# Hybrid layer step: linear attention, windowed attention, state-space scan, gated output

A Trainium2 kernel in Tile, and a series of changes to it. Each change is traced through the code, then its result is given.

Input blocks of 256 columns (320 for the block with the sample tile) are normalised, transposed and split into F32R high and low parts, and `dense` forms each projection from three matmul terms in PSUM. The work runs in phases for gated linear attention (`G`), windowed attention, the state-space scan (`S`) and the output projection with its gate (`C`). Each `Phase` maps its tags to places inside shared SBUF boxes, and calls of one tag rotate over its places. `Order` fixes the sequence in which instructions are emitted: dense units come from one list in order, and generator chains are stepped when their named marks are done. Tile then derives the waits between engines and the release of pool slots from the accesses in that sequence, while the PSUM pools `psF`, `psT`, `psM` and `psU` use 2, 2, 3 and 1 slots.

## The inputs

The reference program's inputs, by name, type and shape:

~~~text
x_prompt: float32 [1, 2048, 1024]
x_sample: float32 [8, 8, 1024]
state_ssm: float32 [1, 8, 8, 64, 64]
state_conv: float32 [1, 8, 3, 768]
state_gla: float32 [1, 8, 4, 32, 64]
cache_swa_k: float32 [1, 8, 128, 2, 64]
cache_swa_v: float32 [1, 8, 128, 2, 64]
p_prompt: float32 [1, 1, 2048, 256]
p_sample: float32 [1, 8, 8, 256]
rel_bias: float32 [32, 4]
norm_w: float32 [1, 1024]
w_in: float32 [1, 1024, 2840]
conv_w: float32 [1, 4, 768]
conv_b: float32 [1, 768]
dt_bias: float32 [1, 8]
a_log: float32 [1, 8]
d_skip: float32 [1, 8]
ssd_norm_w: float32 [1, 512]
gla_w_gk: float32 [1, 16, 128]
gla_b_gk: float32 [1, 128]
gla_norm_w: float32 [1, 64]
q_norm_w: float32 [1, 64]
k_norm_w: float32 [1, 64]
attn_sinks: float32 [1, 4]
w_out: float32 [1, 1024, 1024]
w_pe: float32 [1, 256, 1024]
w_pg: float32 [1, 1024, 1024]
~~~

## The kernel

This version passes the check below. Parts that the changes do not touch are left out, as marked.

~~~python
from contextlib import ExitStack
from functools import partial
import concourse.bass as bass
import concourse.tile as tile
from concourse import mybir
from concourse._compat import with_exitstack
F32 = mybir.dt.float32
F32R = mybir.dt.float32r
I32 = mybir.dt.int32
BF16 = mybir.dt.bfloat16
AF = mybir.ActivationFunctionType
ALU = mybir.AluOpType
AX = mybir.AxisListType
PSUM = bass.MemoryType.PSUM
EPS = 1e-6
NEG = -3.0e38
def bc(ap, pos, n):
    l = [list(e) for e in ap.ap]
    l.insert(pos, [0, n])
    return bass.AP(tensor=ap.tensor, offset=ap.offset, ap=l)
def dram(ap, off, dims):
    return bass.AP(tensor=ap.tensor, offset=ap.offset + off, ap=[list(d) for d in dims])
class Cols(int):
    def __new__(cls, n, cap):
        o = int.__new__(cls, n)
        o.cap = cap
        return o
class Box:
    def __init__(self, pool, tag, size):
        self.pool, self.tag, self.words, self.owner = pool, tag, size // 4, None
    def take(self, owner, words, dtype, key):
        if self.owner is not owner:
            self.owner, self.off, self.dtype = owner, 0, dtype
            self.t = self.pool.tile([128, self.words], dtype, tag=self.tag, name=f"{self.tag}_{owner.name}")
        assert dtype == self.dtype and self.off + words <= self.words, (key, self.tag, self.off + words, self.words)
        self.off += words
        return self.t[:, self.off - words:self.off]
class Phase:
    def __init__(self, name, boxes, plan):
        self.name, self.boxes, self.slots = name, boxes, {}
        self.plan = {k: p.split() for part in plan.split(";") for ks, p in [part.split(":")] for k in ks.split()}
    def tile(self, shape, dtype, tag=None, name=None, cap=0):
        key = tag or name
        places = self.plan[key]
        n = size = 1
        for d in shape[1:]:
            n *= int(d)
            size *= getattr(d, "cap", d)
        if dtype == BF16:
            n, size = n // 2, size // 2
        words = (max(size, cap) + 7) // 8 * 8
        s = self.slots.setdefault(key, [0, {}])
        i = s[0] % len(places)
        s[0] += 1
        if i not in s[1]:
            s[1][i] = (self.boxes[places[i]].take(self, words, F32R if dtype == F32R else F32, key), words)
        ap, room = s[1][i]
        assert words <= room, (key, words, room)
        ap = ap[0:shape[0], 0:n]
        if dtype == BF16:
            ap = ap.bitcast(dtype)
        if len(shape) > 2:
            names = "abcdef"[:len(shape) - 1]
            ap = ap.rearrange("p (%s) -> p %s" % (" ".join(names), " ".join(names)),
                              **{c: int(d) for c, d in zip(names[1:], shape[2:])})
        return ap
class Order:
    def __init__(self):
        self.now, self.done, self.dense, self.chains = 0.0, {}, [], []
    def mark(self, key, lat=0.0):
        self.done[key] = self.now + lat
    def unit(self, cost, fn, *needs):
        self.dense.append((cost, fn, needs))
    def chain(self, gen, ready=0.0):
        self.chains.append([gen, ready, 0.0, ()])
    def due(self, needs, ready=0.0):
        for k in needs:
            if k not in self.done:
                return None
            ready = max(ready, self.done[k])
        return ready
    def step(self, c):
        self.now += c[2]
        try:
            cost, lat, *needs = next(c[0])
            c[1:] = [self.now + lat, cost, needs]
        except StopIteration:
            self.chains.remove(c)
    def run(self):
        dense = self.dense[::-1]
        while dense or self.chains:
# ... lines 92 to 95 left out
            if ready:
                self.step(ready[0])
            elif d is not None and d <= self.now:
                cost, fn, _ = dense.pop()
                self.now += cost
# ... lines 101 to 106 left out
def hybrid_step(ctx: ExitStack, tc: tile.TileContext, I, C, O):
# ... lines 108 to 110 left out
    PE, V, A, G, SP = nc.tensor, nc.vector, nc.scalar, nc.gpsimd, nc.sync
    SEQ = I["x_prompt"].shape[1]
    NT = SEQ // 128
    NB = SEQ // 256
    SB = min(1, NB - 1)
    x_p = I["x_prompt"].rearrange("b s d -> (b s) d")
    x_s = I["x_sample"].rearrange("b t d -> (b t) d")
    p_p = I["p_prompt"].rearrange("l b s d -> (l b s) d")
    p_s = I["p_sample"].rearrange("l b t d -> (l b t) d")
    w_in = I["w_in"].rearrange("l k c -> (l k) c")
    D_IN = w_in.shape[1]
    y_p = O["y_prompt"].rearrange("b s d -> (b s) d")
    y_s = O["y_sample"].rearrange("b t d -> (b t) d")
    def tiles_of(b):
        l = [(2 * b, 0, 128), (2 * b + 1, 128, 128)]
        if b == SB:
            l.append((NT, 256, 64))
        return l
    def ncols(b):
        return Cols(320 if b == SB else 256, 320)
    const = ctx.enter_context(tc.tile_pool(name="const", bufs=1))
    wp = ctx.enter_context(tc.tile_pool(name="wp", bufs=6))
    stg = ctx.enter_context(tc.tile_pool(name="stg", bufs=2))
    up = ctx.enter_context(tc.tile_pool(name="up", bufs=2))
    wpB = ctx.enter_context(tc.tile_pool(name="wpB", bufs=4))
    room = ctx.enter_context(tc.tile_pool(name="room", bufs=1))
# ... lines 137 to 143 left out
    psF = ctx.enter_context(tc.tile_pool(name="psF", bufs=2, space=PSUM))
    psT = ctx.enter_context(tc.tile_pool(name="psT", bufs=2, space=PSUM))
    psM = ctx.enter_context(tc.tile_pool(name="psM", bufs=3, space=PSUM))
    psU = ctx.enter_context(tc.tile_pool(name="psU", bufs=1, space=PSUM))
    def mps(shape, name):
        return psM.tile(shape, F32, tag="m", name=name)
    def cload(src, shape, name, dt=F32):
        t = const.tile(shape, dt, name=name)
        SP.dma_start(out=t, in_=src)
        return t
    def mm(out, lhsT, rhs, start=True, stop=True):
        PE.matmul(out, lhsT=lhsT, rhs=rhs, start=start, stop=stop)
    def tr(out, in_, idn):
        PE.transpose(out, in_, idn)
# ... lines 158 to 161 left out
    def split(src3, hi, lo, scale=1.0):
        nk, ncol = hi.shape[1], hi.shape[2]
        hk = max(1, 1024 // ncol)
        for k0 in range(0, nk, hk):
            k1 = min(nk, k0 + hk)
            raw = stg.tile([128, hk, ncol], F32, tag="raw", name="raw")
            rw = raw[:, 0:k1 - k0]
            for ps, cs, ks, s in src3(k0, k1):
                SP.dma_start(out=raw[ps, ks, cs], in_=s)
            A.activation(out=hi[:, k0:k1], in_=rw, func=AF.Copy, scale=scale)
            if scale == 1.0:
# ... lines 173 to 176 left out
    def wsrc(w, ld, groups):
        def f(k0, k1):
            return [(slice(0, 128), slice(d, d + n), slice(0, k1 - k0),
                     dram(w, k0 * 128 * ld + c, [[ld, 128], [128 * ld, k1 - k0], [1, n]])) for d, c, n in groups]
        return f
    def wslot(src3, scale=1.0, pool=None):
        hi = (pool or wp).tile([128, 8, 256], F32R, tag="w", name="whi")
        lo = (pool or wp).tile([128, 8, 256], F32R, tag="w", name="wlo")
        split(src3, hi, lo, scale)
        return hi, lo
    def wcols(c0, n=256):
        return wsrc(w_in, D_IN, [(0, c0, n)])
    mhalf = const.tile([128, 8], F32, name="mhalf")
    V.memset(mhalf, -0.5)
    epst = const.tile([128, 1], F32, name="epst")
# ... lines 192 to 194 left out
    dt_all = const.tile([128, NT + 1, 8], F32, name="dt_all")
    V.memset(dt_all, 0.0)
    dtb = cload(dram(I["dt_bias"], 0, [[0, 128], [1, 8]]), [128, 8], "dtb")
    def dense(ps, pairs):
        n = len(pairs)
        for i, (lh, ll, rh, rl) in enumerate(pairs):
            mm(ps, lh, rh, i == 0, False)
            mm(ps, lh, rl, False, False)
            mm(ps, ll, rh, False, i == n - 1)
    def dense_F(ps, w, m, uh, ul):
        hi, lo = w
        s = slice(m * 128, m * 128 + 128)
        dense(ps, [(hi[:, k, s], lo[:, k, s], uh[:, k, :], ul[:, k, :]) for k in range(8)])
    def dense_T(ps, w, uh, ul, c0, rows):
        hi, lo = w
        dense(ps, [(uh[:, k, c0:c0 + rows], ul[:, k, c0:c0 + rows], hi[:, k, :], lo[:, k, :]) for k in range(8)])
    gk = g2 = Phase("G", boxes, """wgh:X0; wgl:X1; xt:X7 X8; nwr jk:X6; tv sgn:X3;
        oneh negm relb sg0 qbs attsz kTs:X2; bgk gnw:X5; ss s2 rs:X6 X6; attz00 attz01 qbd0 kTm0:X9; sq:X9;
        q k:X4 X4; glT rmask bd64:X4; v:X5 X5 X5 X5 X5; gl:X5 X5 X5 X5 X5 X5; Sg:X5 X5; wgk:X5;
        attz10 attz11 qbd1:B0; kTm1 S0g:B1; yg:B1 B1; ab g bt eb ke kd:B2 B3""")
    us, loaded, w_nxt = {}, {}, {}
    def load_x(b, i):
        tt, c0, rows = tiles_of(b)[i]
        xt = g2.tile([128, 1024], F32, tag="xt", name="xt")
        SP.dma_start(out=xt[:rows], in_=x_s if tt == NT else x_p[128 * tt:128 * tt + 128])
        if tt == 0:
            SP.dma_start(out=nwr, in_=dram(I["norm_w"], 0, [[0, 128], [1, 1024]]))
        jk = gk.tile([128, 1024], BF16, tag="jk", name="jk")
        ss = g2.tile([128, 1], F32, tag="ss", name="ss")
        A.activation(out=jk[:rows], in_=xt[:rows], func=AF.Square, scale=1.0 / 32.0, accum_out=ss[:rows])
        s2 = g2.tile([128, 1], F32, tag="s2", name="s2")
        G.tensor_scalar(out=s2[:rows], in0=ss[:rows], scalar1=EPS, scalar2=None, op0=ALU.add)
        rs = g2.tile([128, 1], F32, tag="rs", name="rs")
        G.tensor_tensor(out=rs[:rows], in0=s2[:rows], in1=mhalf[:rows, 0:1], op=ALU.pow)
        V.scalar_tensor_tensor(out=xt[:rows], in0=xt[:rows], scalar=rs[:rows, 0:1], in1=nwr[:rows],
                               op0=ALU.mult, op1=ALU.mult)
        loaded[b, i] = xt
    def prep_chain():
        for b in range(NB):
# ... lines 234 to 236 left out
            uh = up.tile([128, 8, n], F32R, tag="uh", name="uh")
            ul = up.tile([128, 8, n], F32R, tag="ul", name="ul")
            for i, (tt, c0, rows) in enumerate(tiles_of(b)):
# ... lines 240 to 242 left out
                for q in range(2):
                    yield 0.45, (6.0 if i == 2 and q == 0 else 1.2)
                    pt = psU.tile([128, 4, 128], F32, tag="u", name="pt")
# ... lines 246 to 253 left out
            od.mark(("u", "G", b), 1.3)
# ... lines 255 to 259 left out
    def used(k):
        od.mark(("U", k))
        k += 2
        if NB <= k < 3 * NB:
            b = k % NB
            uh = up.tile([128, 8, ncols(b)], F32R, tag="uh", name="uh")
            ul = up.tile([128, 8, ncols(b)], F32R, tag="ul", name="ul")
# ... lines 267 to 270 left out
    nwr = gk.tile([128, 1024], F32, name="nwr")
# ... lines 272 to 276 left out
    wg_h = gk.tile([128, 8, 280], F32R, name="wgh")
    wg_l = gk.tile([128, 8, 280], F32R, name="wgl")
# ... lines 279 to 281 left out
    wgk = gk.tile([16, 128], F32, name="wgk")
    SP.dma_start(out=wgk, in_=I["gla_w_gk"].rearrange("l r c -> (l r) c"))
    bgk = gk.tile([128, 1], F32, name="bgk")
    SP.dma_start(out=bgk, in_=dram(I["gla_b_gk"], 0, [[1, 128], [1, 1]]))
    gnw = gk.tile([128, 1], F32, name="gnw")
    for j in range(2):
        SP.dma_start(out=gnw[64 * j:64 * j + 64], in_=dram(I["gla_norm_w"], 0, [[1, 64], [1, 1]]))
    rmask = gk.tile([128, 320], F32, name="rmask")
    SP.dma_start(out=rmask, in_=C["rmask"])
    bd64 = gk.tile([128, 128], F32, name="bd64")
    SP.dma_start(out=bd64, in_=C["bd64"])
    sel8 = const.tile([64, 8], F32, name="sel8")
    SP.dma_start(out=sel8, in_=C["sel8"])
    att_z2 = [[gk.tile([128, 4, 128], F32, name=f"attz{j}{i}") for i in range(2)] for j in range(2)]
    att_s = gk.tile([64, 4, 64], F32, name="attsz")
    qbd2 = [gk.tile([128, 4, 4, 64], F32, name=f"qbd{j}") for j in range(2)]
    qbs = gk.tile([128, 4, 64], F32, name="qbs")
    kTm2 = [gk.tile([128, 2, 2, 128], F32, name=f"kTm{j}") for j in range(2)]
    for t in att_z2[0] + qbd2[:1] + kTm2[:1] + [att_s, qbs] + att_z2[1] + qbd2[1:] + kTm2[1:]:
        G.memset(t, 0.0)
    S_prev = gk.tile([128, 64], F32, name="S0g")
    G.memset(S_prev, 0.0)
    sg0 = gk.tile([128, 8, 64], F32, name="sg0")
    SP.dma_start(out=sg0, in_=dram(I["state_gla"], 0, [[64, 128], [128 * 64, 8], [1, 64]]))
    tv_d = tc.dram_tile([4, 128, 384], F32, name="tvd")
    def bias_chain():
        relb = gk.tile([32, 4], F32, name="relb")
        SP.dma_start(out=relb, in_=I["rel_bias"])
        oneh = gk.tile([32, 384], F32, name="oneh")
        SP.dma_start(out=oneh, in_=C["onehot"])
        negm = gk.tile([128, 384], F32, name="negm")
        SP.dma_start(out=negm, in_=C["negmask"])
        tv = gk.tile([128, 4, 384], F32, name="tv")
# ... lines 315 to 323 left out
    def u_q(b):
        pq = psF.tile([128, ncols(b)], F32, tag="f", name="pq")
        dense_F(pq, w_qk, 0, *us["G", b])
        qs[b] = g2.tile([128, ncols(b)], F32, tag="q", name="q")
        A.activation(out=qs[b], in_=pq, func=AF.Copy, scale=float(32 ** -0.5))
    def u_k(b):
        pk_ = psF.tile([128, ncols(b)], F32, tag="f", name="pk_")
        dense_F(pk_, w_qk, 1, *us["G", b])
        ks[b] = g2.tile([128, ncols(b)], F32, tag="k", name="k")
        V.tensor_copy(ks[b], pk_)
    def u_t(b, i):
        tt, c0, rows = tiles_of(b)[i]
        pT = psT.tile([128, 280], F32, tag="t", name="pT")
        dense_T(pT[:rows], w_g, *us["G", b], c0, rows)
        vt = g2.tile([128, 256], F32, tag="v", name="vt")
        A.activation(out=vt[:rows], in_=pT[:rows, 0:256], func=AF.Copy)
        g = g2.tile([128, 16], F32, tag="gl", name="gl")
# ... lines 341 to 343 left out
        gls.setdefault(b, []).append(g)
        if i == len(tiles_of(b)) - 1:
            od.mark(("T", b), 0.5)
            used(b)
# ... lines 348 to 351 left out
    def fcost(b):
        return 3.3 if b == SB else 2.62
    for b in range(NB):
        old = [("A", b - 2), ("B", b - 2)] if b >= 2 else []
        od.unit(fcost(b), partial(u_q, b), ("u", "G", b), *old)
        od.unit(fcost(b), partial(u_k, b))
        for i in range(len(tiles_of(b))):
            od.unit(2.85, partial(u_t, b, i))
    def gla_a(b):
# ... lines 361 to 367 left out
        glT = gk.tile([16, n], F32, tag="glT", name="glT")
        V.tensor_copy(glT, ptl)
        yield 0.43, 0.5
        py = mps([128, n], "py")
        mm(py, wgk, glT)
        ab = g2.tile([128, n], F32, tag="ab", name="ab")
        A.activation(out=ab, in_=py, func=AF.Abs, bias=bgk[:, 0:1])
        g = g2.tile([128, n], F32, tag="g", name="g")
# ... lines 376 to 379 left out
        bt = g2.tile([128, n], F32, tag="bt", name="bt")
        V.tensor_tensor_scan(out=bt, data0=rmask[:, :n], data1=g, initial=0.0, op0=ALU.mult, op1=ALU.add)
        eb = g2.tile([128, n], F32, tag="eb", name="eb")
        A.activation(out=eb, in_=bt, func=AF.Exp, scale=1.0 / 16.0)
        ke = g2.tile([128, n], F32, tag="ke", name="ke")
        A.activation(out=ke, in_=bt, func=AF.Exp, scale=-1.0 / 16.0)
        kd = g2.tile([128, n], F32, tag="kd", name="kd")
# ... lines 387 to 404 left out
    def gla_b(b):
# ... lines 406 to 416 left out
        if n > 256:
            kTs = gk.tile([64, 128], F32, name="kTs")
# ... lines 419 to 421 left out
        for i, (tt, c0, rows) in enumerate(tl):
            pa = mps([128, 4, 64], "pa")
            if rows == 64:
                mm(pa[0:64], ke[:, c0:c0 + 64], qbs)
                at = att_s
                V.copy_predicated(out=at, mask=bc(stri.bitcast(I32)[:, :], 1, 4), data=pa[0:64])
            else:
                at = att_z[i]
                for c in range(2):
                    s = slice(64 * c, 64 * c + 64)
                    mm(pa[s], ke[:, c0 + 64 * c:c0 + 64 * c + 64], qbd[:, 2 * i + c])
                for c in range(2):
                    s = slice(64 * c, 64 * c + 64)
                    V.copy_predicated(out=at[s, :, s], mask=bc(tri.bitcast(I32)[s, s], 1, 4), data=pa[s])
            atts.append(at)
        yield 0.8, 0.0
# ... lines 438 to 441 left out
        Sg = g2.tile([128, 4, 64], F32, tag="Sg", name="Sg")
        Ss = [S_last[0]]
        for c in range(4):
            V.scalar_tensor_tensor(out=Sg[:, c], in0=Ss[c], scalar=eb[:, 64 * c + 63:64 * c + 64], in1=pu[:, c],
                                   op0=ALU.mult, op1=ALU.add)
            Ss.append(Sg[:, c])
        S_last[0] = Sg[:, 3]
        yield 2.5, 1.5
        yg = g2.tile([128, 2, n], F32, tag="yg", name="yg")
# ... lines 451 to 471 left out
        for po, c0, w in parts:
            sq = g2.tile([128, 2, 256], F32, tag="sq", name="sq")[:, :, 0:w]
# ... lines 474 to 482 left out
        if n > 256:
            sgn = gk.tile([128, 8, 64], F32, name="sgn")
            pU = mps([128, 8, 64], "pU")
            for h in range(4):
                ve = g2.tile([64, 8, 64], F32, tag="sq", name="ve")
# ... lines 488 to 501 left out
    def every(step):
        for b in range(NB):
            yield from step(b)
# ... lines 505 to 511 left out
    def w_setup():
        if wc:
            return
        bias = k1.tile([128, 4, 256], F32, name="bias")
# ... lines 516 to 518 left out
        bias_s = k1.tile([128, 136], F32, name="bias_s")
# ... lines 520 to 523 left out
        sink = k1.tile([128, 4], F32, name="sink")
        SP.dma_start(out=sink, in_=dram(I["attn_sinks"], 0, [[0, 128], [1, 4]]))
        sink_s = k1.tile([128, 1], F32, name="sink_s")
        for e in range(4):
            SP.dma_start(out=sink_s[32 * e:32 * e + 32], in_=dram(I["attn_sinks"], 0, [[1, 4], [0, 8], [1, 1]]))
        qnw = k1.tile([128, 1], F32, name="qnw")
        knw = k1.tile([128, 1], F32, name="knw")
# ... lines 531 to 535 left out
    def w_setup2():
        if "knr" in wc:
            return
        knr = k1.tile([128, 2, 64], F32, name="knr")
        SP.dma_start(out=knr, in_=dram(I["k_norm_w"], 0, [[0, 128], [0, 2], [1, 64]]))
        smr = k1.tile([128, 4, 8], F32, name="smr")
        SP.dma_start(out=smr, in_=C["smr"])
        wc.update(knr=knr, smr=smr)
# ... lines 544 to 546 left out
    def u_qkv(b, i):
# ... lines 548 to 552 left out
        pT = psT.tile([128, 512], F32, tag="t", name="pT")
        dense_T(pT[:rows, 0:256], w_nxt["sq"], uh, ul, c0, rows)
        dense_T(pT[:rows, 256:512], w_nxt["kv"], uh, ul, c0, rows)
        sq = k2.tile([128, 6, 64], F32, tag="sq", name="sq")
        A.activation(out=sq[:rows].rearrange("p a d -> p (a d)"), in_=pT[:rows, 0:384], func=AF.Square, scale=0.125)
        ms = k2.tile([128, 6], F32, tag="ms", name="ms")
        V.tensor_reduce(out=ms[:rows], in_=sq[:rows], axis=AX.X, op=ALU.add)
        G.tensor_scalar(out=ms[:rows], in0=ms[:rows], scalar1=EPS, scalar2=None, op0=ALU.add)
        rs = k2.tile([128, 6], F32, tag="rs", name="rs")
        G.tensor_tensor(out=rs[:rows], in0=ms[:rows], in1=mhalf[:rows, 0:6], op=ALU.pow)
        qk = k2.tile([128, 6, 64], F32, tag="qk", name="qk")
# ... lines 564 to 568 left out
        vv = k0.tile([64, 128], F32, name="vvs") if tt == NT else k3.tile([128, 128], F32, tag="vv", name="vv")
# ... lines 570 to 576 left out
    def swa_front(tt, rows):
        qk = qks[tt]
        pq = psU.tile([128, 3, 128], F32, tag="u", name="pq")
        for j in range(3):
            tr(pq[:, j, :rows], qk[:rows, 2 * j:2 * j + 2].rearrange("p a d -> p (a d)"), ident[:rows, :rows])
        qF = k2.tile([128, 2, 128], F32, tag="qF", name="qF")
        A.activation(out=qF[:, :, :rows], in_=pq[:, 0:2, :rows], func=AF.Copy, scale=wc["qnw"][:, 0:1])
        kF = k0.tile([128, 64], F32, name="kFs") if tt == NT else k3.tile([128, 128], F32, tag="kF", name="kF")
# ... lines 585 to 588 left out
    def softmax(L, mx, sk, parts, nh, K):
        nm = k2.tile([128, 4], F32, tag="nm", name="nm")
        V.tensor_scalar(out=nm[:, :nh], in0=mx[:, :nh], scalar1=-1.0, scalar2=None, op0=ALU.mult)
        es = k2.tile([128, 4], F32, tag="es", name="es")
        V.tensor_tensor(out=es[:, :nh], in0=sk, in1=mx[:, :nh], op=ALU.subtract)
        A.activation(out=es[:, :nh], in_=es[:, :nh], func=AF.Exp)
        sm = k2.tile([128, 4], F32, tag="sm", name="sm")
# ... lines 596 to 601 left out
    def swa_tile(tt):
# ... lines 603 to 607 left out
        K = Cols(128 * len(kb), 256)
        L = k2.tile([128, 4, K], F32, tag="L", name="L")
        mx = k2.tile([128, 4], F32, tag="mx", name="mx")
# ... lines 611 to 623 left out
        for i, t in enumerate(kb):
# ... lines 625 to 627 left out
            PT = k2.tile([128, 4, 128], F32, tag="PT", name="PT")
# ... lines 629 to 635 left out
        ys = k3.tile([128, 2, 128], F32, tag="ys", name="ys")
# ... lines 637 to 639 left out
        if tt == NT - 1:
            w_setup2()
            kn = k1.tile([128, 2, 64], F32, name="kn")
# ... lines 643 to 645 left out
    def swa_sample():
# ... lines 647 to 656 left out
        kn = k0.tile([64, 2, 64], F32, name="kns")
# ... lines 658 to 663 left out
        kc = k0.tile([128, 8, 128], F32, name="kc")
        SP.dma_start(out=kc, in_=dram(I["cache_swa_k"], 0, [[128, 128], [128 * 128, 8], [1, 128]]))
        vc = k0.tile([128, 8, 128], F32, name="vc")
        SP.dma_start(out=vc, in_=dram(I["cache_swa_v"], 0, [[128, 128], [128 * 128, 8], [1, 128]]))
        kcF = k0.tile([128, 8, 128], F32, name="kcF")
        qb = k0.tile([128, 8, 2, 2, 8], F32, name="qb")
# ... lines 670 to 681 left out
        L = k0.tile([128, 2, 136], F32, name="Ls")
        mx = k0.tile([128, 4], F32, name="mxs")
# ... lines 684 to 691 left out
        sk2 = k0.tile([128, 2], F32, name="sk2")
        V.tensor_copy(sk2, wc["sink_s"].to_broadcast([128, 2]))
        softmax(L, mx, sk2, 128, 2, 136)
        PTc = k0.tile([128, 2, 128], F32, name="PTc")
        PTn = k0.tile([64, 2, 128], F32, name="PTn")
        G.memset(PTn, 0.0)
        for f in range(2):
            pe = k0.tile([128, 4, 8], F32, tag="pe", name="pe")
# ... lines 700 to 716 left out
        ys = k3.tile([128, 2, 128], F32, tag="ys", name="yss")
# ... lines 718 to 721 left out
    def u_gate(b, j):
        n = ncols(b)
        if j == 0:
            gates[b] = k2.tile([128, 4, n], F32, tag="gate", name="gate"), k2.tile([128, 2, n], F32, tag="yl", name="yl")
            for tt, c0, rows in tiles_of(b):
                SP.dma_start(out=gates[b][1][:, :, c0:c0 + rows], in_=mix_d[tt][:, 4:6, :rows])
        pg = psF.tile([128, n], F32, tag="f", name="pg")
        dense_F(pg, w_nxt["gg" if j < 2 else "sg"], j % 2, *us["W", b])
        gth = k2.tile([128, n], F32, tag="gth", name="gth")
# ... lines 731 to 739 left out
    def swa_end(b):
        yield 0, 0, ("g", b), *[("po", t[0]) for t in tiles_of(b)]
        gate, yl = gates[b]
        G.tensor_tensor(out=yl, in0=yl, in1=gate[:, 0:2], op=ALU.mult)
        for tt, c0, rows in tiles_of(b):
            SP.dma_start(out=mix_d[tt][:, 4:6, :rows], in_=yl[:, :, c0:c0 + rows])
        for tt, c0, rows in tiles_of(b):
            G.tensor_tensor(out=yss[tt][:, :, :rows], in0=yss[tt][:, :, :rows], in1=gate[:, 2:4, c0:c0 + rows], op=ALU.mult)
            SP.dma_start(out=mix_d[tt][:, 6:8, :rows], in_=yss[tt][:, :, :rows])
        od.mark(("end", b))
    def qkv_units(b):
        for i, (tt, c0, rows) in enumerate(tiles_of(b)):
            s = place[tt]
            need = [("kF", tile_at[s - 2])] if s >= 2 else ["wqkv"]
            if NT > tt >= 4:
                need.append(("po", tt - 4))
            od.unit(5.25, partial(u_qkv, b, i), ("u", "W", b), *need)
    def gate_units(b):
        for j in range(4):
            od.unit(fcost(b), partial(u_gate, b, j), "wg", *([("end", b - 2)] if b >= 2 else []))
# ... lines 760 to 767 left out
    def swa_tiles(odd):
        for tt in range(odd, NT, 2):
            yield from swa_tile(tt)
# ... lines 771 to 773 left out
    od.chain(every(swa_end))
    s0 = s1 = s2p = Phase("S", boxes, """ones dta acT tail dec cw cb_ dsk snw alog nea af ef xrs:X0; halo:X0 X0; xr4 xr5:X0; xr0:X7;
        xr1 xr2 xr3:X8; sones afs:X0; xc:X1 X9; par2 cdp decs:X1; sst0 sst1 sst2 sst3:X2; cio:X3; S0s:X3 X3; ab:X4 X4; zs rr:X5;
        ea xdt cbm:X6; xdl:X9; BT:X6 X9; th:X6 X7; S:X9 X9""")
    sc = {}
    def s_prelude():
        yield 1.5, 1.0, ("end", min(SB + 1, NB - 1))
        NH = (NT + 1) * 8
        NP = NT * 8
        ones = s1.tile([128, 128], F32, name="ones")
        G.memset(ones, 1.0)
        sones = s1.tile([64, 64], F32, name="sones")
        SP.dma_start(out=sones, in_=C["sones"])
        cw = s1.tile([128, 6, 4], F32, name="cw")
        for k in range(4):
            SP.dma_start(out=cw[:, :, k], in_=dram(I["conv_w"], k * 768, [[1, 128], [128, 6], [1, 1]]))
        cb_ = s1.tile([128, 6], F32, name="cb_")
# ... lines 791 to 793 left out
        dsk = s1.tile([128, 4], F32, name="dsk")
        for j in range(2):
            SP.dma_start(out=dsk[64 * j:64 * j + 64], in_=dram(I["d_skip"], j, [[0, 64], [2, 4]]))
        snw = s1.tile([128, 4], F32, name="snw")
        SP.dma_start(out=snw, in_=dram(I["ssd_norm_w"], 0, [[1, 128], [128, 4]]))
        alog = s1.tile([128, 8], F32, name="alog")
        SP.dma_start(out=alog, in_=dram(I["a_log"], 0, [[0, 128], [1, 8]]))
        nea = s1.tile([128, 8], F32, name="nea")
        A.activation(out=nea, in_=alog, func=AF.Exp)
        dtf = dt_all.rearrange("p t h -> p (t h)")
        dtw = s1.tile([128, 4, NH], F32, tag="xrs", cap=544, name="dtw")
# ... lines 805 to 817 left out
        dta = s1.tile([128, NT + 1, 8], F32, name="dta")
        V.scalar_tensor_tensor(out=dta, in0=dt_all, scalar=-1.0, in1=bc(nea, 1, NT + 1), op0=ALU.mult, op1=ALU.mult)
        dtaf = dta.rearrange("p t h -> p (t h)")
        yield 0.8, 12.0
        acT = s1.tile([128, NT + 1, 8], F32, name="acT")
        tail = s1.tile([128, NT + 1, 8], F32, name="tail")
        dec = s1.tile([128, NT, 4], F32, name="dec")
# ... lines 825 to 831 left out
        for g in range(2):
            A.activation(out=dec[64 * g:64 * g + 64], in_=pc[64 * g:64 * g + 64].rearrange("p (t h) -> p t h", h=8)[:, :, 4 * g:4 * g + 4],
                         func=AF.Exp)
        A.activation(out=tail[:, 0:NT], in_=tail[:, 0:NT], func=AF.Exp)
        af_d = tc.dram_tile([NP, 128], F32, name="afd")
        ea_d = tc.dram_tile([NP, 128], F32, name="ead")
        af = s1.tile([128, 128], F32, name="af")
# ... lines 839 to 842 left out
        ef = s1.tile([128, 128], F32, name="ef")
# ... lines 844 to 857 left out
        afs = s1.tile([8, 2, 64], F32, name="afs")
# ... lines 859 to 862 left out
        dz = s1.tile([64, 8, 8], F32, tag="xrs", name="dz")
        V.tensor_tensor(out=dz, in0=bc(das, 1, 8), in1=bc(sel8[:, :], 2, 8), op=ALU.mult)
        pc = mps([128, 8, 8], "pcd")
        mm(pc, ones[0:64, :], dz.rearrange("p b h -> p (b h)"))
        decs = s1.tile([128, 8, 8], F32, name="decs")
        A.activation(out=decs, in_=pc, func=AF.Exp)
        sc.update(ones=ones, cw=cw, cb_=cb_, dsk=dsk, snw=snw, acT=acT, tail=tail, dec=dec, decs=decs, af_d=af_d, ea_d=ea_d,
                  afs_d=afs_d, eas_d=eas_d)
        od.mark("pre")
    xrs, xcs, halos, zss, sst, pre = {}, {}, {}, {}, [], {}
    def conv(acc, x, m):
        V.tensor_scalar(out=acc, in0=x(3), scalar1=sc["cw"][:, m, 3:4], scalar2=sc["cb_"][:, m:m + 1], op0=ALU.mult, op1=ALU.add)
        for k in (2, 1, 0):
            V.scalar_tensor_tensor(out=acc, in0=x(k), scalar=sc["cw"][:, m, k:k + 1], in1=acc, op0=ALU.mult, op1=ALU.add)
    def silu2(acc):
        th = s2p.tile([128, 2, Cols(acc.shape[2], 320)], F32, tag="th", name="th")
        A.activation(out=th, in_=acc, func=AF.Tanh)
        V.scalar_tensor_tensor(out=acc, in0=th, scalar=1.0, in1=acc, op0=ALU.add, op1=ALU.mult)
    def s_block(b):
        halos[b] = s0.tile([128, 6, 3], F32, tag="halo", name="halo")
        xcs[b] = s0.tile([128, 6, ncols(b)], F32, tag="xc", name="xc")
        if b != SB:
            return
        cst = s1.tile([24, 768], F32, tag="cio", cap=1024, name="cst")
        SP.dma_start(out=cst, in_=dram(I["state_conv"], 0, [[768, 24], [1, 768]]))
        xrs[0] = s1.tile([128, 6, 8, 11], F32, tag="xrs", name="xrs")
# ... lines 889 to 892 left out
        xrs[1] = s1.tile([128, 6, 64], F32, tag="S0s", cap=512, name="rs_")
        for q in range(4):
            t = s1.tile([128, 8, 64], F32, name=f"sst{q}")
            SP.dma_start(out=t, in_=dram(I["state_ssm"], 2 * q * 4096, [[64, 128], [8 * 4096, 8], [1, 64]]))
            sst.append(t)
        pre["par2"] = s1.tile([128, 2, 64], F32, name="par2")
        SP.dma_start(out=pre["par2"], in_=C["par2"])
    def u_x(b, m):
# ... lines 901 to 904 left out
        xr = s0.tile([128, 259], F32, tag=f"xr{m}", name=f"xr{m}")
        pf = psF.tile([128, n], F32, tag="f", name="pfx")
# ... lines 907 to 918 left out
        if m == 5:
            silu2(xc[:, 4:6])
            od.mark(("bc", b), 6.0)
        if m in (1, 3):
            silu2(xc[:, m - 1:m + 1])
        if m == 3:
            od.mark(("x", b), 6.0)
            if b == NB - 1:
                c_weights(0)
    def u_z(b, m):
        n = ncols(b)
        if m == 0:
            zss[b] = s1.tile([128, 4, n], F32, tag="zs", name="zs")
        pf = psF.tile([128, n], F32, tag="f", name="pfz")
        dense_F(pf, w_nxt["z%d" % (m // 2)], m % 2, *us["S", b])
        th = s2p.tile([128, 2, n], F32, tag="th", name="th")
        A.activation(out=th[:, 0], in_=pf, func=AF.Tanh)
        V.scalar_tensor_tensor(out=zss[b][:, m], in0=th[:, 0], scalar=1.0, in1=pf, op0=ALU.add, op1=ALU.mult)
        if m == 3:
            od.mark(("z", b), 0.8)
            used(2 * NB + b)
            if b == NB - 1:
                c_weights(1)
    def decays(tt, R):
        acT = sc["acT"]
        ab = s1.tile([128, 8, R], F32, tag="ab", cap=1024, name="ab")
        ea = s1.tile([128, 4, 128] if R == 128 else [128, 8, 64], F32, tag="ea", name="ea")
# ... lines 946 to 949 left out
        else:
            G.memset(ab[64:128], 0.0)
            SP.dma_start(out=ab[0:64], in_=dram(sc["afs_d"][:, :], 0, [[0, 64], [1, 512]]))
            SP.dma_start(out=ea, in_=dram(sc["eas_d"][:, :], 0, [[0, 128], [1, 512]]))
        G.tensor_tensor(out=ab[:R], in0=ab[:R], in1=bc(acT[:R, tt, :], 2, R), op=ALU.subtract)
        V.tensor_scalar(out=ab[:R], in0=ab[:R], scalar1=0.0, scalar2=None, op0=ALU.min)
        A.activation(out=ab[:R], in_=ab[:R], func=AF.Exp)
        pre[tt] = ab, ea
    def ssd_front(tt, c0, R, xc):
        ab, ea = pre.pop(tt)
        cc = slice(c0, c0 + R)
        pb = psU.tile([128, 128], F32, tag="u", name="pbt")
        tr(pb[:R], xc[:, 4, cc], ident)
        BT = s2p.tile([128, 128], F32, tag="BT", name="BT")
        A.activation(out=BT[:R], in_=pb[:R], func=AF.Copy)
        cbm = s2p.tile([128, 2, R], F32, tag="cbm", cap=256, name="cbm")
        for g in range(2):
            s = slice(64 * g, 64 * g + 64)
            pcb = mps([128, R], "pcb")
            mm(pcb[:R], xc[s, 4, cc], xc[s, 5, cc])
            V.tensor_tensor(out=cbm[:R, g], in0=pcb[:R], in1=tri if R == 128 else stri, op=ALU.mult)
        V.tensor_tensor(out=ab[:R].rearrange("p (g r) t -> p g r t", g=2), in0=ab[:R].rearrange("p (g r) t -> p g r t", g=2),
                        in1=bc(cbm[:R], 2, 4), op=ALU.mult)
        if R == 128:
            G.tensor_tensor(out=ea, in0=ea, in1=bc(xc[:, 5, cc], 1, 4), op=ALU.mult)
        else:
            cdp = s1.tile([128, 2, 64], F32, name="cdp")
            for g in range(2):
                for j in range(2):
                    V.tensor_tensor(out=cdp[64 * j:64 * j + 64, g], in0=xc[64 * g:64 * g + 64, 5, cc],
                                    in1=pre["par2"][64 * g:64 * g + 64, j], op=ALU.mult)
                G.tensor_tensor(out=ea[:, 4 * g:4 * g + 4], in0=ea[:, 4 * g:4 * g + 4], in1=bc(cdp[:, g], 1, 4), op=ALU.mult)
        return BT, ab, ea
    def ssd_x(tt, c0, R, xc):
        cc = slice(c0, c0 + R)
        px = mps([128, 4, 128], "pxt")
        for m in range(4):
            tr(px[:R, m], xc[:, m, cc], ident)
        xdt = s2p.tile([128, 8, 64], F32, tag="xdt", name="xdt")
        V.tensor_tensor(out=xdt[:R], in0=px[:R].rearrange("p m (j d) -> p (m j) d", j=2), in1=bc(dt_all[:R, tt, :], 2, 64), op=ALU.mult)
        if R == 64:
            G.memset(xdt[64:128], 0.0)
        xdl = s2p.tile([128, 8, 64], F32, tag="xdl", name="xdl")
        G.tensor_tensor(out=xdl[:R], in0=xdt[:R], in1=bc(sc["tail"][:R, tt, :], 2, 64), op=ALU.mult)
        return xdt, xdl
    def combine(xc, c0, rows, py):
        for m in range(4):
            V.scalar_tensor_tensor(out=xc[:, m, c0:c0 + rows], in0=xc[:, m, c0:c0 + rows], scalar=sc["dsk"][:, m:m + 1],
                                   in1=py[m // 2][:, m % 2], op0=ALU.mult, op1=ALU.add)
    S_ref = []
    def ssd_chunk(b, tt, c0):
        xc = xcs[b]
        if tt == 0:
            S_cur = s2p.tile([128, 256], F32, tag="S", name="Sssd0")
# ... lines 1004 to 1006 left out
        yield 0.43, 0, ("x", b)
        xdt, xdl = ssd_x(tt, c0, 128, xc)
        yield 1.9, 3.0
        S = S_ref[0]
        py = [psT.tile([128, 2, 128], F32, tag="t", name="pys") for g in range(2)]
        for h in range(8):
            g = h // 4
            o = py[g][64 * (h % 2):64 * (h % 2) + 64, h // 2 % 2]
            mm(o, xdt[:, h], sc_[:, h], True, False)
            mm(o, S[64 * g:64 * g + 64, 64 * (h % 4):64 * (h % 4) + 64], ce[64 * g:64 * g + 64, h % 4], False, True)
        combine(xc, c0, 128, py)
        yield 0.45, 0
        pst = mps([128, 256], "pst")
        for g in range(2):
            mm(pst[64 * g:64 * g + 64], BT[:, 64 * g:64 * g + 64], xdl[:, 4 * g:4 * g + 4].rearrange("p h d -> p (h d)"))
        Sn = s2p.tile([128, 256], F32, tag="S", name="Sn")
        G.tensor_tensor(out=Sn.rearrange("p (r d) -> p r d", r=4), in0=S.rearrange("p (r d) -> p r d", r=4),
                        in1=bc(sc["dec"][:, tt, :], 2, 64), op=ALU.mult)
        V.tensor_tensor(out=Sn, in0=Sn, in1=pst, op=ALU.add)
        S_ref[0] = Sn
        od.mark(("ch", tt), 1.2)
    def ssd_sample(b, c0):
        tt, xc = NT, xcs[b]
        BT, sc_, ce = ssd_front(tt, c0, 64, xc)
        yield 0.43, 0, ("x", b)
        xdt, xdl = ssd_x(tt, c0, 64, xc)
        cs_o = s1.tile([64, 6, 128], F32, tag="cio", name="cs_o")
        for q in range(2):
# ... lines 1035 to 1043 left out
        py = [psT.tile([128, 2, 64], F32, tag="t", name="pyss") for g in range(2)]
        for h in range(8):
            mm(py[h // 4][64 * (h % 2):64 * (h % 2) + 64, h // 2 % 2], xdt[:, h], sc_[:, h], h % 4 < 2, False)
        for q in range(4):
            yield 0.43, 0.0
# ... lines 1049 to 1051 left out
            S0 = s2p.tile([128, 4, 128], F32, tag="S0s", name="S0s")
            A.activation(out=S0, in_=pt, func=AF.Copy)
            yield 0.3, 0.6
            for j in range(2):
                h = 2 * q + j
                o = py[q // 2][64 * j:64 * j + 64, q % 2]
                for e in range(4):
                    mm(o[:, 16 * e:16 * e + 16], S0[:, e, 64 * j:64 * j + 64], ce[:, h, 16 * e:16 * e + 16], False,
                       e == 3 and q % 2 == 1)
        combine(xc, c0, 64, py)
        Bx = s1.tile([64, 2, 8, 64], F32, tag="cio", name="Bx")
        V.tensor_tensor(out=Bx, in0=bc(BT[0:64].rearrange("p (g n) -> p g n", g=2), 2, 8),
                        in1=bc(bc(sel8[:, :], 1, 2), 3, 64), op=ALU.mult)
        for q in range(4):
            yield 0.43, 1.3
            pst = mps([128, 8, 64], "psts")
            mm(pst, xdl[0:64, 2 * q:2 * q + 2].rearrange("p h d -> p (h d)"), Bx[:, q // 2].rearrange("p b n -> p (b n)"))
            for j in range(2):
                s = slice(64 * j, 64 * j + 64)
                G.tensor_tensor(out=sst[q][s], in0=sst[q][s], in1=bc(sc["decs"][s, :, 2 * q + j], 2, 64), op=ALU.mult)
            V.tensor_tensor(out=sst[q], in0=sst[q], in1=pst, op=ALU.add)
            SP.dma_start(out=dram(O["ssm_sample"], 2 * q * 4096, [[64, 128], [8 * 4096, 8], [1, 64]]), in_=sst[q])
        od.mark(("ch", tt), 1.2)
    def ssd():
        chunks = [(b, *t) for b in range(NB) for t in tiles_of(b)]
        yield 0, 0, "pre", ("po", NT - 1)
        decays(0, 128)
        for i, (b, tt, c0, rows) in enumerate(chunks):
            yield 0.53, 3.5 if i == 0 else 0.0, ("bc", b)
            yield from (ssd_chunk(b, tt, c0) if rows == 128 else ssd_sample(b, c0))
            if i + 1 < len(chunks):
                decays(chunks[i + 1][1], chunks[i + 1][3])
        yield 0.22, 1.5
# ... lines 1085 to 1087 left out
        sf = s1.tile([128, 2, 128], F32, tag="ab", name="sf")
# ... lines 1089 to 1094 left out
    def s_norm(b):
        n = ncols(b)
        yield 0, 0, ("z", b), *[("ch", t[0]) for t in tiles_of(b)]
        y, zs = xcs[b][:, 0:4], zss[b]
        V.tensor_tensor(out=y, in0=y, in1=zs, op=ALU.mult)
        A.activation(out=zs, in_=y, func=AF.Square)
        rr = s1.tile([128, 2, n], F32, tag="rr", name="rr")
# ... lines 1102 to 1119 left out
    def conv_state():
        yield 0.33, 0, ("x", NB - 1), "ssd"
        cp_o = s1.tile([3, 6, 128], F32, tag="ab", name="cp_o")
# ... lines 1123 to 1131 left out
    for b in range(NB):
        for i, m in enumerate((4, 5, 0, 1, 2, 3)):
            need = [("u", "S", b), "wx", "pre"] + ([("norm", b - 2)] if b >= 2 else [])
            if b == 0 and i >= 2:
                need.append(("po", NT - 1))
            od.unit(fcost(b), partial(u_x, b, m), *need)
# ... lines 1138 to 1142 left out
    od.chain(conv_state())
    c1 = c2 = wp2 = Phase("C", boxes, """w:X2 X3 X1 X4 X0 X5; mh ml:uh0 uh1; ph pl:uh0; mx:ul0 X9; h:ul0 X9 X8; p:ul0 ul0;
        hh hl:ul1; th:X9; weh:X6; wel:X7 X7 uh1 ul1""")
    wo = I["w_out"].rearrange("l k c -> (l k) c")
# ... lines 1147 to 1149 left out
    def osrc(i):
        def f(k0, k1):
            l = []
            kn = min(k1, 6) - k0
            if kn > 0:
                l.append((slice(0, 128), slice(0, 256), slice(0, kn),
                          dram(wo, k0 * 128 * 1024 + 256 * i, [[1024, 128], [128 * 1024, kn], [1, 256]])))
            for k in range(max(k0, 6), k1):
                for g in range(2):
                    l.append((slice(64 * g, 64 * g + 64), slice(0, 256), k - k0,
                              dram(wo, (768 + 128 * g + 64 * (k - 6)) * 1024 + 256 * i, [[1024, 64], [1, 256]])))
            return l
        return f
    def c_weights(part):
        if part == 0:
            for i in range(4):
                wos.append(wslot(osrc(i), pool=wp2 if i == 3 else wp))
                od.mark(("wo", i // 2), 6.0 * (i + 1))
            load(0)
            load_p(0)
        elif part == 1:
            for i in range(2):
                wgs.append(wslot(wsrc(wg_, 1024, [(0, 256 * i, 256)]), pool=wpB))
            od.mark(("wgc", 0), 10.0)
    def last_weights():
        yield 0, 0, ("norm", NB - 1), "ssd", "cstate"
        load(1)
        for i in range(2, 4):
            wgs.append(wslot(wsrc(wg_, 1024, [(0, 256 * i, 256)]), pool=wp2))
        weh = wp2.tile([128, 2, 1024], F32R, name="weh")
        wes.append(weh)
        for k in range(2):
            for i in range(2):
                lo = wp2.tile([128, 1, 512], F32R, tag="wel", name="wel")
                split(wsrc(we[128 * k:128 * k + 128], 1024, [(0, 512 * i, 512)]), weh[:, k:k + 1, 512 * i:512 * i + 512], lo, scale=0.5)
                wes.append(lo)
        od.mark(("wgc", 1), 14.0)
    order = list(range(NT)) + [NT]
    cst_, ps_ = {}, {}
    def load_p(i):
        tt = order[i]
        R = 64 if tt == NT else 128
        p = c2.tile([128, 256], F32, tag="p", name="p")
        SP.dma_start(out=p[:R], in_=p_s if tt == NT else p_p[128 * tt:128 * tt + 128])
        ps_[i] = p
    def load(i):
        tt = order[i]
        R = 64 if tt == NT else 128
        mx = c2.tile([128, 8, 128], F32, tag="mx", name="mx")
        SP.dma_start(out=mx[:, :, :R], in_=mix_d[tt][:, :, :R])
        mh = c2.tile([128, 8, 128], F32R, tag="mh", name="mh")
        ml = c2.tile([128, 8, 128], F32R, tag="ml", name="ml")
        A.activation(out=mh[:, :, :R], in_=mx[:, :, :R], func=AF.Copy)
        V.tensor_tensor(out=ml[:, :, :R], in0=mx[:, :, :R], in1=mh[:, :, :R].bitcast(F32), op=ALU.subtract)
        h = c2.tile([128, 1024], F32, tag="h", name="h")
        SP.dma_start(out=h[:R], in_=x_s if tt == NT else x_p[128 * tt:128 * tt + 128])
        cst_[i] = R, mh, ml, h
        od.mark(("in", i), 5.0)
    def u_out(i, j):
        R, mh, ml, h = cst_[i]
        po = psF.tile([128, 512], F32, tag="f", name="poC")
        for e in range(2):
            hi, lo = wos[2 * j + e]
            dense(po[:R, 256 * e:256 * e + 256], [(mh[:, k, :R], ml[:, k, :R], hi[:, k], lo[:, k]) for k in range(8)])
        V.tensor_tensor(out=h[:R, 512 * j:512 * j + 512], in0=po[:R], in1=h[:R, 512 * j:512 * j + 512], op=ALU.add)
        if j == 1:
            od.mark(("h", i), 0.8)
        elif i == 1:
            load(2)
    def u_turn(i):
        R, mh, ml, h = cst_[i]
        p = ps_[i]
        hh = c1.tile([128, 8, 128], F32R, tag="hh", name="hh")
        hl = c1.tile([128, 8, 128], F32R, tag="hl", name="hl")
        for q in range(2):
            pt = mps([128, 4, 128], "pth")
            for j in range(4):
                k = 4 * q + j
                tr(pt[:, j, :R], h[:R, 128 * k:128 * k + 128], ident[:R, :R])
            o = hh[:, 4 * q:4 * q + 4, :R]
            A.activation(out=o, in_=pt[:, :, :R], func=AF.Copy)
            V.tensor_tensor(out=hl[:, 4 * q:4 * q + 4, :R], in0=pt[:, :, :R], in1=o.bitcast(F32), op=ALU.subtract)
        ph = c1.tile([128, 2, 128], F32R, tag="ph", name="ph")
        pl = c1.tile([128, 2, 128], F32R, tag="pl", name="pl")
        pt = psU.tile([128, 2, 128], F32, tag="u", name="ptp")
        for j in range(2):
            tr(pt[:, j, :R], p[:R, 128 * j:128 * j + 128], ident[:R, :R])
        A.activation(out=ph[:, :, :R], in_=pt[:, :, :R], func=AF.Copy)
        V.tensor_tensor(out=pl[:, :, :R], in0=pt[:, :, :R], in1=ph[:, :, :R].bitcast(F32), op=ALU.subtract)
        th = c2.tile([128, 1024], F32, tag="th", name="th")
        cst_[i] = R, h, hh, hl, ph, pl, th
        if i + 1 < len(order):
            load_p(i + 1)
        od.mark(("turn", i), 1.8)
    def u_gate2(i, j):
        R, h, hh, hl, ph, pl, th = cst_[i]
        tt = order[i]
        cs = slice(512 * j, 512 * j + 512)
        pg = psT.tile([128, 512], F32, tag="t", name="pgC")
        for e in range(2):
            hi, lo = wgs[2 * j + e]
            dense(pg[:R, 256 * e:256 * e + 256], [(hh[:, k, :R], hl[:, k, :R], hi[:, k], lo[:, k]) for k in range(8)])
        A.activation(out=th[:R, cs], in_=pg[:R], func=AF.Tanh, scale=0.5)
        pe = mps([128, 512], "peC")
        weh = wes[0]
        dense(pe[:R], [(ph[:, k, :R], pl[:, k, :R], weh[:, k, cs], wes[1 + 2 * k + j][:, 0]) for k in range(2)])
        V.scalar_tensor_tensor(out=th[:R, cs], in0=th[:R, cs], scalar=1.0, in1=pe[:R], op0=ALU.add, op1=ALU.mult)
        V.tensor_tensor(out=h[:R, cs], in0=th[:R, cs], in1=h[:R, cs], op=ALU.add)
        if j == 1:
            SP.dma_start(out=y_s if tt == NT else y_p[128 * tt:128 * tt + 128], in_=h[:R])
            if i + 3 < N:
                load(i + 3)
    od.chain(last_weights())
    N = len(order)
# ... lines 1264 to 1274 left out
_INS = ["x_prompt", "x_sample", "state_ssm", "state_conv", "state_gla", "cache_swa_k", "cache_swa_v",
# ... lines 1276 to 1278 left out
def _outs(seq):
    return [("y_prompt", (1, seq, 1024)), ("y_sample", (8, 8, 1024)),
            ("ssm_prompt", (1, 1, 8, 64, 64)), ("conv_prompt", (1, 1, 3, 768)), ("gla_prompt", (1, 1, 4, 32, 64)),
            ("swa_k_prompt", (1, 1, 128, 2, 64)), ("swa_v_prompt", (1, 1, 128, 2, 64)),
            ("ssm_sample", (1, 8, 8, 64, 64)), ("conv_sample", (1, 8, 3, 768)), ("gla_sample", (1, 8, 4, 32, 64)),
            ("swa_k_sample", (1, 8, 128, 2, 64)), ("swa_v_sample", (1, 8, 128, 2, 64))]
# ... lines 1285 to 1321 left out
def kernel(**inputs):
# ... lines 1323 to 1329 left out
    for name in _INS:
        a = _np.ascontiguousarray(inputs[name])
        arrays[f"in_{name}_dram"] = a
        I[name] = nc.dram_tensor(f"in_{name}_dram", a.shape, _mybir.dt.from_np(a.dtype), kind="ExternalInput").ap()
    for name, a in _consts().items():
        arrays[f"c_{name}_dram"] = a
        C[name] = nc.dram_tensor(f"c_{name}_dram", a.shape, _mybir.dt.from_np(a.dtype), kind="ExternalInput").ap()
    outs = _outs(inputs["x_prompt"].shape[1])
    for name, shape in outs:
        O[name] = nc.dram_tensor(f"out_{name}_dram", shape, _mybir.dt.float32, kind="ExternalOutput").ap()
# ... lines 1340 to 1344 left out
~~~

## The check

Each version is built for the chip and then run in the instruction-level simulator with its race detector on. The run must end, and the outputs must be finite and agree with the reference within bounds. A version can fail by a data race (a PSUM bank conflict among them), a semaphore race, a deadlock, NaN or inf, wrong values, a read of memory that it has not written, or a refusal by the build. The simulator fills memory that was never written with NaN and refuses most reads of bytes that still belong to an earlier tile. Tile gives a tile its slot at its first write; tiles of one tag take their slots in the order in which the code first writes them, while other ready work may be reordered; a deadlock over slots is found when the kernel is built.

## Change 1, to the kernel above

~~~diff
--- before.py
+++ after.py
@@ -64,6 +64,12 @@
             ap = ap.rearrange("p (%s) -> p %s" % (" ".join(names), " ".join(names)),
                               **{c: int(d) for c, d in zip(names[1:], shape[2:])})
         return ap
+LAT = {
+    "x_s": 6.0, "x_t": 2.2, "u": 1.6, "T": 0.8, "glT": 0.7, "A": 9.0, "As": 10.5, "kT": 1.0, "pa": 0.3,
+    "Sg": 1.6, "sqg": 1.2, "ve": 1.5, "qk": 3.6, "kF": 0.9, "qF": 0.9, "sm": 5.6, "PT": 1.2, "kc": 6.0,
+    "kcF": 1.2, "sms": 4.5, "PTs": 1.0, "bc": 6.0, "x": 7.0, "xdt": 3.0, "xdl": 0.2, "ch": 1.2, "cs": 1.0,
+    "xdts": 2.0, "S0": 0.9, "Bx": 1.5, "dec0": 3.5, "dec": 1.5, "y2": 3.0
+}
 class Order:
     def __init__(self):
         self.now, self.done, self.dense, self.chains = 0.0, {}, [], []
@@ -241,8 +247,8 @@
                     load_x(b, i)
                 xt = loaded.pop((b, i))
                 for q in range(2):
-                    yield 0.45, (6.0 if i == 2 and q == 0 else 1.2)
-                    pt = psU.tile([128, 4, 128], F32, tag="u", name="pt")
+                    yield 0.45, LAT["x_s"] if i == 2 and q == 0 else LAT["x_t"]
+                    pt = mps([128, 4, 128], "pt") if b == 0 else psU.tile([128, 4, 128], F32, tag="u", name="pt")
                     for j in range(4):
                         k = 4 * q + j
                         tr(pt[:, j, :rows], xt[:rows, 128 * k:128 * k + 128], ident[:rows, :rows])
@@ -251,7 +257,7 @@
                     V.tensor_tensor(out=ul[:, 4 * q:4 * q + 4, c0:c0 + rows], in0=pt[:, :, :rows],
                                     in1=o.bitcast(F32), op=ALU.subtract)
             us["G", b] = uh, ul
-            od.mark(("u", "G", b), 1.3)
+            od.mark(("u", "G", b), LAT["u"])
             SP.dma_start(out=uh_d[b], in_=uh.bitcast(F32))
             SP.dma_start(out=ul_d[b], in_=ul.bitcast(F32))
             for i in range(2):
~~~

The change adds a table `LAT`, takes two latencies of `prep_chain` and its mark from it, and gives `pt` a `psM` slot for block 0. Two things are to be checked: whether the three `psM` slots of tag `m` are released in the order their tiles are first written, and whether every consumer of `us["G", b]` is still emitted after its writes.

With more than one block `SB` is 1, so block 0 has two tiles; with two values of `q`, four `pt` tiles pass through `psM`. Each is 512 fp32 per partition, one bank, and the pools still use 2 + 2 + 3 + 1 = 8 banks. The `tr` calls write a `pt`, and `V.tensor_tensor` into `ul` reads it in the same pass of the `q` loop. These instructions need `xt`, `ident`, `uh` and `ul`, never another tile of tag `m`. A later `m` tile that gets a `pt`'s slot therefore waits only for reads already emitted. The units of block 0, and the chains they feed, come after the mark, so none of their tiles holds an `m` slot ahead of a `pt`. No cycle passes through a `pt`. Blocks from 1 on keep `psU`.

`us["G", b] = uh, ul` and the mark stand after both loops of one generator, whose internal order no latency can alter. `u_q(b)` carries the need `("u", "G", b)`, and `due` returns `None` while that key is missing from `self.done`. `u_k` and `u_t` stand behind `u_q` in the list, which `dense.pop()` takes in order. The values 2.2 and 1.6 only make a step ready later, `LAT["x_s"]` is 6.0 as before, and the other `LAT` entries are read nowhere. Every consumer follows the writes.

Verdict: it passes the check.

Result: the version passed the check.

## Change 2, to the kernel above

~~~diff
--- before.py
+++ after.py
@@ -922,7 +922,7 @@
         if m in (1, 3):
             silu2(xc[:, m - 1:m + 1])
         if m == 3:
-            od.mark(("x", b), 6.0)
+            od.mark(("x", b), 3.0)
             if b == NB - 1:
                 c_weights(0)
     def u_z(b, m):
~~~

The change lowers the latency given with the mark `("x", b)` in `u_x` from 6.0 to 3.0. Two things are to be checked: whether `ssd_x` is still emitted after every write of `xcs[b]` that it reads, and whether the emission order that results lets the `psM` and `psT` slots be released without a cycle of waits.

The units of a block are appended in the order `(4, 5, 0, 1, 2, 3)` and popped in that order, so `m == 3` comes last. There the mark follows `silu2(xc[:, m - 1:m + 1])`, and planes 0 and 1 were finished at `m == 1`. Both `ssd_chunk` and `ssd_sample` stop at `yield 0.43, 0, ("x", b)`, and `due` returns `None` until that key exists. `ssd_x` is emitted after the writes of planes 0 to 3 at any latency; 3.0 only moves the ready time, and Tile takes its waits from the accesses.

`px`, each `pcb` and each `pst` are read by a `V.tensor_tensor` before the next `yield`, so their `psM` slots never wait for code emitted later. The two `py` tiles fill `psT`. `ssd_chunk` reads them in `combine` within one step. `ssd_sample` holds them over the four passes of its `q` loop, which need `S0` and `ce`, and the same generator writes the next pair after `combine`. `u_x` and `u_z` use `psF`, and `u_gate2` indexes `wes[0]`, which `last_weights` fills only after `"ssd"`. No circle of slots closes.

Verdict: it passes the check.

Result: the version passed the check.

## Change 3, on top of change 2

~~~diff
--- before.py
+++ after.py
@@ -918,7 +918,7 @@
             conv(xc[:, m, 256:320].rearrange("p (b t) -> p b t", t=8), lambda k: xrs[0][:, m, :, k:k + 8], m)
         if m == 5:
             silu2(xc[:, 4:6])
-            od.mark(("bc", b), 6.0)
+            od.mark(("bc", b), 3.0)
         if m in (1, 3):
             silu2(xc[:, m - 1:m + 1])
         if m == 3:
@@ -1006,7 +1006,7 @@
         BT, sc_, ce = ssd_front(tt, c0, 128, xc)
         yield 0.43, 0, ("x", b)
         xdt, xdl = ssd_x(tt, c0, 128, xc)
-        yield 1.9, 3.0
+        yield 1.9, 1.0
         S = S_ref[0]
         py = [psT.tile([128, 2, 128], F32, tag="t", name="pys") for g in range(2)]
         for h in range(8):
@@ -1166,7 +1166,6 @@
                 wos.append(wslot(osrc(i), pool=wp2 if i == 3 else wp))
                 od.mark(("wo", i // 2), 6.0 * (i + 1))
             load(0)
-            load_p(0)
         elif part == 1:
             for i in range(2):
                 wgs.append(wslot(wsrc(wg_, 1024, [(0, 256 * i, 256)]), pool=wpB))
@@ -1185,28 +1184,24 @@
                 wes.append(lo)
         od.mark(("wgc", 1), 14.0)
     order = list(range(NT)) + [NT]
-    cst_, ps_ = {}, {}
-    def load_p(i):
-        tt = order[i]
-        R = 64 if tt == NT else 128
-        p = c2.tile([128, 256], F32, tag="p", name="p")
-        SP.dma_start(out=p[:R], in_=p_s if tt == NT else p_p[128 * tt:128 * tt + 128])
-        ps_[i] = p
+    cst_ = {}
     def load(i):
         tt = order[i]
         R = 64 if tt == NT else 128
         mx = c2.tile([128, 8, 128], F32, tag="mx", name="mx")
         SP.dma_start(out=mx[:, :, :R], in_=mix_d[tt][:, :, :R])
+        p = c2.tile([128, 256], F32, tag="p", name="p")
+        SP.dma_start(out=p[:R], in_=p_s if tt == NT else p_p[128 * tt:128 * tt + 128])
         mh = c2.tile([128, 8, 128], F32R, tag="mh", name="mh")
         ml = c2.tile([128, 8, 128], F32R, tag="ml", name="ml")
         A.activation(out=mh[:, :, :R], in_=mx[:, :, :R], func=AF.Copy)
         V.tensor_tensor(out=ml[:, :, :R], in0=mx[:, :, :R], in1=mh[:, :, :R].bitcast(F32), op=ALU.subtract)
         h = c2.tile([128, 1024], F32, tag="h", name="h")
         SP.dma_start(out=h[:R], in_=x_s if tt == NT else x_p[128 * tt:128 * tt + 128])
-        cst_[i] = R, mh, ml, h
+        cst_[i] = R, mh, ml, h, p
         od.mark(("in", i), 5.0)
     def u_out(i, j):
-        R, mh, ml, h = cst_[i]
+        R, mh, ml, h, p = cst_[i]
         po = psF.tile([128, 512], F32, tag="f", name="poC")
         for e in range(2):
             hi, lo = wos[2 * j + e]
@@ -1214,11 +1209,10 @@
         V.tensor_tensor(out=h[:R, 512 * j:512 * j + 512], in0=po[:R], in1=h[:R, 512 * j:512 * j + 512], op=ALU.add)
         if j == 1:
             od.mark(("h", i), 0.8)
-        elif i == 1:
-            load(2)
+            if i + 2 < len(order):
+                load(i + 2)
     def u_turn(i):
-        R, mh, ml, h = cst_[i]
-        p = ps_[i]
+        R, mh, ml, h, p = cst_[i]
         hh = c1.tile([128, 8, 128], F32R, tag="hh", name="hh")
         hl = c1.tile([128, 8, 128], F32R, tag="hl", name="hl")
         for q in range(2):
@@ -1238,8 +1232,6 @@
         V.tensor_tensor(out=pl[:, :, :R], in0=pt[:, :, :R], in1=ph[:, :, :R].bitcast(F32), op=ALU.subtract)
         th = c2.tile([128, 1024], F32, tag="th", name="th")
         cst_[i] = R, h, hh, hl, ph, pl, th
-        if i + 1 < len(order):
-            load_p(i + 1)
         od.mark(("turn", i), 1.8)
     def u_gate2(i, j):
         R, h, hh, hl, ph, pl, th = cst_[i]
@@ -1257,8 +1249,6 @@
         V.tensor_tensor(out=h[:R, cs], in0=th[:R, cs], in1=h[:R, cs], op=ALU.add)
         if j == 1:
             SP.dma_start(out=y_s if tt == NT else y_p[128 * tt:128 * tt + 128], in_=h[:R])
-            if i + 3 < N:
-                load(i + 3)
     od.chain(last_weights())
     N = len(order)
     for j in range(2):
~~~

The change shortens two latencies, folds `load_p` into `load`, and calls `load(i + 2)` at the end of `u_out(i, 1)` instead of the calls in `u_out(1, 0)` and `u_gate2(i, 1)`. Two things are to be checked: whether `load(1)` in `last_weights` is emitted before `load(2)`, and whether the `p` and `h` places that `load(i + 2)` writes hold nothing that `u_turn` or `u_gate2` must still read.

`load(1)` waits behind `("norm", NB - 1), "ssd", "cstate"`, while `load(2)` ends `u_out(0, 1)`, which unpacks only `cst_[0]`. No printed line orders them. An exchange would swap calls 1 and 2 of each tag, and the earlier call would take `X9` while the scan may still use it. From `i = 3` on, `load(i)` is call `i` either way.

`p` has two places, so `load(i + 2)` writes the place of tile `i`. `u_turn(i)` transposes the `h` columns that `u_out(i, 1)` completes, so it is emitted after that unit, whose last act is this load. It then reads a later tile's rows. From tile 3 on this holds in either order, for each tile but the last two.

`h` has three places. In the version it starts from, `u_gate2(i, 1)` calls `load(i + 3)`, which reuses the `mh` place of tile `i + 1`; the unit list must therefore put `u_out(i + 1, 1)` earlier. That unit now loads tile `i + 3` over `h` of tile `i`. `u_gate2(i, 1)` adds to those rows and stores them as tile `i`. Its sum also remains in tile `i + 3`'s `h`, which for the last load is the sample tile. Both `y` outputs are wrong.

Verdict: it gives wrong values.

Result: the version gave wrong values.

~~~text
output 0 (1, 2048, 1024): relative error 8.909e-01 (under 2e-2 is asked for); farthest at (0, 1583, 168): 0.1070842444896698 for -793.6425170898438
output 1 (8, 8, 1024): relative error 1.181e-01 (under 2e-2 is asked for); farthest at (3, 6, 140): -30.03338623046875 for 72.9944076538086
output 2 (1, 1, 8, 64, 64): relative error 1.583e-05 (under 2e-2 is asked for); farthest at (0, 0, 7, 3, 3): 33.22905349731445 for 33.230045318603516
output 3 (1, 1, 3, 768): relative error 4.299e-07 (under 2e-2 is asked for); farthest at (0, 0, 1, 320): -2.85732102394104 for -2.8573286533355713
output 4 (1, 1, 4, 32, 64): relative error 2.381e-06 (under 2e-2 is asked for); farthest at (0, 0, 1, 2, 39): -64.02629089355469 for -64.02689361572266
[cut]
~~~
